# A change to a kernel

A Trainium2 kernel in raw Bass. Each change is traced through the code before it is run; then its result is given, and at the end why.

## The inputs

From the reference program:

~~~python
D_MODEL = 1024
BATCH = 1
SEQ = 256
DEPTH = 2
RET_HEADS = 4
RET_QK_DIM = 128
RET_V_DIM = 256
MLSTM_HEADS = 4
MLSTM_QK_DIM = 128
MLSTM_V_DIM = 256
CONV_WIDTH = 4
CHUNK = 128
D_FF = -(-8 * D_MODEL // (3 * 256)) * 256
ROPE_BASE = 10000.0
NORM_EPS = 1e-5
DEEPNORM_ALPHA = (2 * DEPTH) ** 0.25
DEEPNORM_BETA = (8 * DEPTH) ** -0.25
RET_QK = RET_HEADS * RET_QK_DIM
RET_V = RET_HEADS * RET_V_DIM
ML_QK = MLSTM_HEADS * MLSTM_QK_DIM
ML_V = MLSTM_HEADS * MLSTM_V_DIM
IN_SIZES = (RET_QK, RET_QK, RET_V, RET_V, 2 * ML_QK, ML_V, ML_V, MLSTM_HEADS, MLSTM_HEADS, D_MODEL, D_MODEL)
IN_BETA = (1.0, 1.0, DEEPNORM_BETA, 1.0, 1.0, DEEPNORM_BETA, 1.0, 1.0, 1.0, 1.0, 1.0)
IN_OFFSETS = tuple(int(o) for o in np.cumsum(IN_SIZES)[:-1])
D_IN = int(sum(IN_SIZES))
HEAD_DIM = 64
D_MIX = D_MODEL
N_HEADS_TOTAL = D_MIX // HEAD_DIM
N_HEADS_DIL = N_HEADS_TOTAL // 2
N_LRU_BLOCKS = N_HEADS_TOTAL // 4
N_HEADS_SB = N_HEADS_TOTAL // 4
W_DIL = N_HEADS_DIL * HEAD_DIM
def setup_inputs(seed=0):
    out = dict(first_inputs(seed))
    for name, value in second_inputs(seed + 1).items():
        if name != "x":
            out[name + "_2"] = value
    return out
def setup_inputs(seed=0):
    import zlib
    import numpy as np
    out = dict(_drawn_inputs(seed))
    spreads = {}
    factors = {'b_merge': 8.0,
     'conv_b': 8.0,
     'ret_norm_g': 8.0,
     'mlstm_norm_g': 8.0,
     'norm_gain_2': 4.582,
     'conv_b_2': 3.469,
     'gate_a_b_2': 33.561,
     'gate_x_b_2': 22.343}
    for name, (base, spread) in spreads.items():
        noise = np.random.default_rng([zlib.crc32(name.encode()), seed]).standard_normal(out[name].shape)
        drawn = base * np.exp(spread * noise) if base else spread * noise
        out[name] = __import__('jax').numpy.asarray(drawn.astype(out[name].dtype))
    for name, factor in factors.items():
        out[name] = (out[name] * factor).astype(out[name].dtype)
    return out
~~~

## The kernel

This version passes the check below. Parts that the changes do not touch are left out, as marked.

~~~python
from contextlib import ExitStack
import numpy as np
import concourse.bass as bass
from concourse import mybir
F32 = mybir.dt.float32
F32R = mybir.dt.float32r
ALU = mybir.AluOpType
ACT = mybir.ActivationFunctionType
AX = mybir.AxisListType
P = 128
S = 256
D = 1024
DEPTH = 2
# ... lines 14 to 19 left out
RMS_EPS = 1e-6
NEG = -1.0e30
KU = 4
# ... lines 23 to 34 left out
PAR = {}
# ... lines 36 to 77 left out
def units_of(A):
    out = []
    def cols(w, c0, n, skew=0):
# ... lines 81 to 83 left out
        while k0 < ks:
            nk = ks % KU if ks % KU and k0 == ks - 3 * KU - ks % KU else KU
# ... lines 86 to 109 left out
    for l in range(DEPTH):
# ... lines 111 to 118 left out
B1 = ("mv0", "mv1", "gate", "mqk0", "mqk1", "rv0", "rv1", "rq", "rk", "ga0", "ga1", "gb0", "gb1", "rg0", "rg1", "mo0", "mo1",
      "yr0", "yr1", "ym0", "ym1", "out0", "out1", "ff0", "ff1", "ff2", "ff3", "ff4", "ff5", "ff6", "ff7", "ff8", "ff9", "ff10",
      "dn0", "dn1")
B2 = ("q", "k", "av", "ag", "cqk", "b", "cvg", "o0", "o1")
AUX1 = ("gt", "gm", "gb", "d0", "d1", "d2", "d3", "s0", "s1", "v00", "v01", "s2", "v10", "v11", "s3", "v20", "v21", "v30", "v31",
        "tq0", "tq1", "tk0", "tk1", "rs0", "rs1", "rp0", "rs2", "rp1", "rs3", "rp2", "rp3",
        "or0", "or1", "or2", "or3", "om0", "om1", "om2", "om3", "xa00", "xa01", "xa10", "xa11", "f00", "f01", "f10", "f11",
        "xb00", "xb01", "xb10", "xb11")
AUX2 = ("r00", "r01", "r10", "r11", "S0", "S1", "S2", "S3", "T0", "T1", "S4", "S5", "V0", "T2", "T3", "S6", "S7", "V1", "T4", "T5",
        "V2", "c0", "c1", "T6", "T7", "c2", "c3", "V3", "l0", "l1", "k0", "k1", "k2", "k3", "p0", "p1",
        "x00", "x01", "x10", "x11")
SIDE1 = {
    "mqk0": ((), ("gt",), ("ls1",), ("conv 0 0", "ls2")),
    "mqk1": (("conv 0 1",), ("conv 0 2", "gm"), ("conv 0 3", "scan"), ("conv 1 0", "gb")),
    "rv0": (("conv 1 1", "d 0", "d 1"), ("conv 1 2", "d 2"), ("conv 1 3", "d 3"), ("silu",)),
    "rv1": ((), ("s 0",), ("s 1", "v 0 0"), ("v 0 1",)),
    "rq": (("s 2", "v 1 0"), ("v 1 1",), ("s 3", "v 2 0"), ("v 2 1",)),
    "rk": (("v 3 0",), ("v 3 1",), ("hm1", "tq 0"), ("tq 1", "hm2")),
    "ga0": ((), (), ("tk 0",), ("tk 1",)),
# ... lines 138 to 143 left out
SIDE2 = {
# ... lines 145 to 149 left out
    "o0": (("cg", "l3"), ("sp 0", "l4")),
    "o1": (("sp 1", "l5"), ()),
}
YPOS = {0: 0, 1: 1, 2: 2, 3: 3, 6: 4, 7: 5, 4: 6, 5: 7}
def tables(units):
    at, end, half, n, h, u = {}, {}, {}, 0, 0, 0
    for l in range(DEPTH):
        for name in B1:
            at[name, l], n = n, n + 1
            u += 1 if name == "gate" else 5 if (name, l) == ("mv0", 0) else 6 if name in ("dn0", "dn1") else 2
            end[name, l] = u
            if name in ("out1", "ff0", "ff1", "dn1") or (l == 1 and name in ("mv0", "mv1")):
                h += 1
                half[name, l] = h
    for l in range(DEPTH):
        for name in B2:
            at[name, l], n = n, n + 1
            u += 2
            end[name, l] = u - 1 + (name == "o1") if name in ("o0", "o1") else u
            if name == "o0":
                end[name, l] = u + 1
            if name == "o1":
                end[name, l] = u
            if name in ("q", "k", "o0", "o1"):
                h += 1
                half[name, l] = h
    assert u == len(units)
    aux, n = {}, 0
    for l in range(DEPTH):
        for name in AUX1:
            aux[name, l], n = n, n + 1
    for l in range(DEPTH):
        for name in AUX2:
            if (l, name[0]) != (1, "x"):
                aux["2" + name, l], n = n, n + 1
    return at, end, half, aux
def program(nc, A, out):
    units = units_of(A)
    NU = len(units)
    AT, END, HALF, AUX = tables(units)
    raw_at, cum = [16] * HEAD, [0] * RAW
    for u in range(HEAD, NU):
# ... lines 192 to 194 left out
    with top:
        def sb(name, shape, dt=F32, ctx=top):
            return ctx.enter_context(nc.sbuf_tensor(name, shape, dt))
        def sem(name):
            return top.enter_context(nc.semaphore(name))
        cst = sb("cst", [P, NCST])
        par = sb("par", [P, DEPTH, NPAR])
# ... lines 202 to 206 left out
        X = sb("X", [P, 2, D])
        xh = sb("xh", [P, 8, S], F32R)
        xl = sb("xl", [P, 8, S], F32R)
        rows2 = sb("rows2", [P, D])
# ... lines 211 to 243 left out
        with ExitStack() as areas:
            a4 = lambda n, s, d=F32: sb(n, s, d, areas)
            yh, yl = a4("yh", [P, 8, S], F32R), a4("yl", [P, 8, S], F32R)
# ... lines 247 to 251 left out
            xc = a4("xc", [P, 2, S])
# ... lines 253 to 258 left out
            ee = sb("ee", [P, H, 384], F32, areas)
        ps = [top.enter_context(nc.psum_tensor(f"ps{i}", [P, 512], F32)) for i in range(8)]
        s_raw = [sem(f"s_raw{i}") for i in range(RAW)]
        s_first = [sem(f"s_first{u}") for u in range(HEAD)]
        s_hi, s_lo, s_used, s_half = sem("s_hi"), sem("s_lo"), sem("s_used"), sem("s_half")
# ... lines 264 to 271 stand in the diff
        s_vec, s_act = sem("s_vec"), sem("s_act")
        s_abs, s_exp, s_logf, s_gcol, s_gbias = sem("s_abs"), sem("s_exp"), sem("s_logf"), sem("s_gcol"), sem("s_gbias")
        s_dec, s_conv, s_mqk, s_vstat, s_mvar, s_mstd = (
            sem("s_dec"), sem("s_conv"), sem("s_mqk"), sem("s_vstat"), sem("s_mvar"), sem("s_mstd"))
        s_rot, s_rstat, s_rvar, s_rsd, s_gated, s_sph = (
            sem("s_rot"), sem("s_rstat"), sem("s_rvar"), sem("s_rsd"), sem("s_gated"), sem("s_sph"))
        s_mixed, s_mixh, s_mix, s_gate, s_ffm, s_hidh, s_hid, s_hbias = (
            sem("s_mixed"), sem("s_mixh"), sem("s_mix"), sem("s_gate"), sem("s_ffm"), sem("s_hidh"), sem("s_hid"), sem("s_hbias"))
        s_rope, s_den, s_prob, s_silu, s_yraw, s_yh, s_y = (
            sem("s_rope"), sem("s_den"), sem("s_prob"), sem("s_silu"), sem("s_yraw"), sem("s_yh"), sem("s_y"))
        s_ln, s_tail, s_stick, s_conv2, s_lra, s_lre, s_lrv, s_lrs = (
            sem("s_ln"), sem("s_tail"), sem("s_stick"), sem("s_conv2"), sem("s_lra"), sem("s_lre"), sem("s_lrv"), sem("s_lrs"))
        def C(name, a=0, b=None, rows_=P):
            o, n = CST[name]
            return cst[0:rows_, o + a:o + (n if b is None else b)]
        def R(name, l, a=0, b=None, rows_=P):
            o, n = PAR[name]
# ... lines 289 to 294 stand in the diff
        def main(name, l):
            g = AT[name, l]
            return ps[2 * (g % 2)], ps[2 * (g % 2) + 1]
        def freed(name, l, t):
            g = AT[name, l]
            gates = sum(g > AT["gate", i] for i in range(DEPTH)) if g % 2 == AT["gate", 0] % 2 and t == 1 else 0
            return s_free[2 * (g % 2) + t], g // 2 - gates
        def done(name, l, t=1):
            return (s_half, HALF[name, l]) if t == 0 and (name, l) in HALF else (s_used, END[name, l])
        def aux(name, l):
            i = AUX[name, l]
            return ps[4 + i % 4], s_fill[i % 4], s_drain[i % 4], i // 4
        xT = hml[:, :, :].rearrange("p t c -> p (t c)").rearrange("p (k c) -> p k c", k=8)
        xTsrc = A["xT"].rearrange("(k p) c -> p k c", p=P)
        st6 = small[:, 0:24].rearrange("p (t c s) -> p t c s", t=2, c=2)
        mv2 = small[:, 24:28].rearrange("p (t s) -> p t s", t=2)
        rsd = small[:, 28:30]
# ... lines 312 to 327 left out
        xn = lambda t: sg2[:, 4 * t:4 * t + 4, :].rearrange("p k t -> p (k t)")
# ... lines 329 to 331 left out
        def weights(r, u):
            nk, n = units[u][:2]
# ... lines 334 to 347 left out
        def sync(sp):
            for u in range(NU):
                nk, n, parts, _ = units[u]
                dst = source(u)[:, 0:nk * n].rearrange("p (k c) -> p k c", k=nk)
                if u >= HEAD + RAW:
                    sp.wait_ge(s_lo, 2 * (u - RAW + 1))
                if u in (0, 2, 3):
                    q = max(u - 1, 0)
                    k0, n_ = FIRST[q]
                    sp.dma_start(xT[:, k0:k0 + n_, :], xTsrc[:, k0:k0 + n_, :]).then_inc(s_xT[q], 16)
                for src, c0, w in parts:
                    sp.dma_start(dst[:, :, c0:c0 + w], src).then_inc(landed(u), 16)
                if u == 5:
                    sp.dma_start(par[:, :, :], A["par"].rearrange("l p n -> p l n")).then_inc(s_par, 16)
                if u == 7:
                    sp.dma_start(cst[:, :], A["cst"]).then_inc(s_cst, 16)
                if u == 18:
# ... lines 365 to 371 stand in the diff
            def power(o, in_, n, before, v, after):
                pool.wait_ge(before, v)
                pool.tensor_tensor(o, in_, C("mhalf", 0, n), ALU.pow).then_inc(after, 1)
            def layer_rows(g, b, l):
                pool.dma_start(rows[:, 0, :], A[g][l:l + 1, :].partition_broadcast(P)).then_inc(s_row, 16)
                pool.dma_start(rows[:, 1, :], A[b][l:l + 1, :].partition_broadcast(P)).then_inc(s_row, 16)
            pool.memset(gb[:, 0, :], 1.0).then_inc(s_warm, 1)
            pool.wait_ge(s_cst, 16)
            pool.dma_start(gw[:, :, :], A["gw"][0:4].rearrange("n p c -> p n c")).then_inc(s_gw, 16)
            for l in range(DEPTH):
# ... lines 382 to 385 left out
                for t in range(2):
                    power(rsd[:, t:t + 1], rsd[:, t:t + 1], 1, s_var, 4 * l + t + 1, s_rstd)
                pool.wait_ge(s_xn, 8 * l + 4)
                layer_rows("ln2_g", "ln2_b", l)
                if l == DEPTH - 1:
                    pool.dma_start(rows2[:, :], A["norm_gain"][0:1, :].partition_broadcast(P)).then_inc(s_row2, 16)
                for t in range(2):
                    power(rsd[:, t:t + 1], rsd[:, t:t + 1], 1, s_var, 4 * l + 2 + t + 1, s_rstd)
                    if l == DEPTH - 1:
                        power(rsd[:, t:t + 1], rsd[:, t:t + 1], 1, s_ms, t + 1, s_rms)
            for l in range(DEPTH):
                pool.wait_ge(s_rm, 4 * l + 4)
                gain = A["norm_gain"][l + 1:l + 2, :] if l < DEPTH - 1 else A["final_gain"][0:1, :]
                pool.dma_start(rows2[:, :], gain.partition_broadcast(P)).then_inc(s_row2, 16)
                if l == 1:
                    _, _, drained, n = aux("2l1", 0)
                    pool.wait_ge(drained, n + 1)
                    pool.dma_start(gw[:, :, :], A["gw"][4:8].rearrange("n p c -> p n c")).then_inc(s_gw, 16)
                for t in range(2):
                    power(rsd[:, t:t + 1], rsd[:, t:t + 1], 1, s_ms, 2 * l + 2 + t + 1, s_rms)
        def tensor(pe):
# ... lines 407 to 418 left out
            def open_bank(name, l, t):
                free, v = freed(name, l, t)
                if v > 0:
                    pe.wait_ge(free, v)
                return main(name, l)[t]
            def open_aux(name, l):
                bank, fill, drained, n = aux(name, l)
                if n > 0:
                    pe.wait_ge(drained, n)
                return bank, fill
            def aux_done(name, l):
                _, _, drained, n = aux(name, l)
                pe.wait_ge(drained, n + 1)
            def main_done(name, l, t):
                free, v = freed(name, l, t)
                pe.wait_ge(free, v + 1)
# ... lines 435 to 437 left out
            def x_whole(v):
                def ready(k):
# ... lines 440 to 447 left out
            def x_part(v):
                def ready(k, t):
# ... lines 450 to 452 left out
            def tok3(o, lh, ll, k, t, h_, l_, start):
                mm(o, lh[:, k, tok_half(t)], h_, start)
                mm(o, lh[:, k, tok_half(t)], l_, False)
                return mm(o, ll[:, k, tok_half(t)], h_, False)
# ... lines 457 to 460 left out
            def group(plan, steps, name, l, nu, lh, ll, ready, mode):
                banks = [open_bank(name, l, t) for t in range(2)]
                k, slot = 0, 0
                for i in range(nu):
                    u, nk, h_, l_ = take()
# ... lines 466 to 482 left out
            def half_k(t, bank, lh, ll, ready, k, unit, last, mid=None, mid_at=2):
                u, nk, h_, l_ = unit
# ... lines 485 to 495 left out
            def by_half(name, l, head, tail, lh, ll, ready, mid, mid_at=3):
                k = 0
                for i in range(head):
                    unit = take()
                    for t in range(2):
                        bank = open_bank(name, l, t) if i == 0 else main(name, l)[t]
                        half_k(t, bank, lh, ll, ready, k, unit, False)
                    k += unit[1]
                last = [take() for _ in range(tail)]
                for t in range(2):
                    bank = main(name, l)[t] if head else open_bank(name, l, t)
                    kt = k
                    for unit in last:
                        end = unit is last[-1]
                        half_k(t, bank, lh, ll, ready, kt, unit, end, mid if t == 1 and end else None, mid_at)
                        kt += unit[1]
            def pair(a, b, l, ready, after, third, fifth):
# ... lines 513 to 520 left out
                last = take()
# ... lines 522 to 533 left out
            def gate(l):
                bank = open_bank("gate", l, 0)
                u, nk, h_, l_ = take()
# ... lines 537 to 617 left out
            def gated_ready(tag, l):
                def ready(k):
# ... lines 620 to 622 left out
            def mix_ready(l):
                def ready(k, t=0):
# ... lines 625 to 627 left out
            def hidden_ready(l):
                def ready(k, t=0):
# ... lines 630 to 749 left out
            def lru_gates(l):
# ... lines 751 to 753 left out
                pe.wait_ge(s_gw, 16 * (l + 1))
# ... lines 755 to 761 left out
            def values_and_gates(l):
                bv, bg = open_bank("cvg", l, 0), open_bank("cvg", l, 1)
                for n in range(2):
                    u, nk, h_, l_ = take()
                    pe.wait_ge(s_lo, 2 * u + 2)
                    for kk in range(nk):
                        k = KU * n + kk
                        for t in range(2):
                            tok3(bv[:, 256 * t:256 * t + 256], xh, xl, k, t, h_[:, kk, 0:256], l_[:, kk, 0:256], k == 0 and t == 0)
                        for j in range(2):
                            cs = slice(256 + P * j, 384 + P * j)
                            r = col3(bg[:, S * j:S * j + S], xh, xl, k, h_[:, kk, cs], l_[:, kk, cs], k == 0 and j == 0)
                        if kk == nk - 1:
                            r.then_inc(s_used, 1)
# ... lines 776 to 779 left out
            def project(l, turn_first):
                for c in range(2):
                    name = f"o{c}"
                    bank = [open_bank(name, l, t) for t in range(2)]
                    u, nk, h_, l_ = take()
                    pe.wait_ge(s_lo, 2 * u + 2)
                    for k in range(4):
                        if c == 0:
                            y_ready(l, k)
                        for t in range(2):
                            r = tok3(bank[t][:, :], yh, yl, k, t, h_[:, k, :], l_[:, k, :], k == 0)
                        if k == 3:
                            r.then_inc(s_used, 1)
                        if k % 2 == 1:
# ... lines 794 to 799 stand in the diff
                            if t == 0 and k0 == 4:
                                pe.wait_ge(s_lo, 2 * u + 2)
                            for k in (k0, k0 + 1):
                                if t == 0 and c == 0:
                                    y_ready(l, k)
                                r = tok3(main(f"o{c}", l)[t][:, :], yh, yl, k, t, h_[:, k - 4, :], l_[:, k - 4, :], False)
                            if k0 == 6:
                                r.then_inc(s_half if t == 0 else s_used, 1)
                                if t == 1 and c == 0:
                                    turn_first()
            for l in range(DEPTH):
                tag, at = ("xb", 1) if l == 0 else ("2x", 0)
                one = lambda name, mode: group(SIDE2, steps2, name, l, 2, xh, xl, x_whole(4 + l), mode)
                pair("q", "k", l, x_part(4 + l), lambda: turn_x(at, tag, 1, 4 * l, xn(1), s_rm), nothing, nothing)
# ... lines 814 to 818 left out
                project(l, nothing if l == DEPTH - 1 else lambda: turn_x(0, "2x", 0, 4, xn(0), s_rm))
            assert use == NU
        def scalar(act):
# ... lines 822 to 827 left out
            def highs(upto):
                nonlocal high
                while high < min(upto, NU):
# ... lines 831 to 833 left out
                    if u >= RING:
                        act.wait_ge(s_used, u - RING + 1)
                    if units[u][1] == 8:
                        hi, _, src = gate_columns_of(u)
                        act.activation(hi, src, ACT.Copy).then_inc(s_hi, 1)
                    else:
                        act.activation(stretch(wh, u, 0, m), source(u)[:, 0:m], ACT.Copy).then_inc(s_hi, 1)
# ... lines 841 to 844 left out
            def own(r):
                nonlocal count
                count += 1
                r.then_inc(s_act, 1)
                act.wait_ge(s_act, count)
            def main_full(name, l, t=1):
                act.wait_ge(*done(name, l, t))
# ... lines 852 to 865 left out
            def split_x(tag, l, t, v):
                for q in range(2):
                    bank, fill, drained, n = aux(f"{tag}{t}{q}", l)
                    act.wait_ge(fill, n + 1)
                    act.activation(xh[:, 4 * q:4 * q + 4, tok_half(t)], bank[:, :].rearrange("p (k t) -> p k t", k=4), ACT.Copy).then_inc(s_xh, 1)
# ... lines 871 to 874 left out
            def copy_mv(l, t, c):
                main_full(f"mv{c}", l, t)
                act.activation(mv[:, t, 2 * c:2 * c + 2, 0:256], main(f"mv{c}", l)[t][:, :].rearrange("p (h d) -> p h d", h=2),
                               ACT.Copy).then_inc(freed_by(f"mv{c}", l, t), 1)
# ... lines 879 to 881 left out
            def floor_of_max(l):
                act.wait_ge(s_gbias, l + 1)
                bank, _, drained, _ = aux("gb", l)
                act.activation(gcol[:, 1, :, :], bank[:, 0:8].rearrange("p (t h) -> p t h", t=2), ACT.Exp).then_inc(drained, 1)
            def decay(l, h):
                _, _, drained, n = aux(f"d{h}", l)
                act.wait_ge(drained, n + 1)
                act.activation(dd_of(h), dd_of(h), ACT.Exp).then_inc(s_dec, 1)
            def conv_bias(l, i, j):
                if j == 0:
                    name, o0 = f"mqk{i}", PAR["convw"][0] + 16 * i
# ... lines 893 to 898 left out
            def silu_qk(l):
                act.preload_act_table_set("silu_and_others")
                free, v = freed("mqk1", l, 1)
                act.wait_ge(free, v + 1)
                act.activation(mqk[:, :, :], mqk[:, :, :], ACT.Silu).then_inc(s_mqk, 1)
            def ml_values(l, h, t):
                bank, _, drained, _ = aux(f"v{h}{t}", l)
# ... lines 906 to 908 left out
                act.activation(hml[:, t, DV * h:DV * h + DV], bank[:, 0:256], ACT.Copy).then_inc(drained, 1)
            def copy_rv(l, c):
                main_full(f"rv{c}", l)
                for t in range(2):
                    act.activation(rv[:, t, col_half(c)], main(f"rv{c}", l)[t][:, :], ACT.Copy).then_inc(freed_by(f"rv{c}", l, t), 1)
            def ret_turn(l, which, t):
                bank, fill, drained, n = aux(f"t{which}{t}", l)
                act.wait_ge(fill, n + 1)
                dst = rqT if which == "q" else rkT
                act.activation(dst[:, :, tok_half(t)], bank[:, :].rearrange("p (h c) -> p h c", h=4), ACT.Copy).then_inc(drained, 1)
            def ret_values(l, h):
                bank, _, drained, _ = aux(f"rp{h}", l)
                act.wait_ge(s_rstat, 4 * l + h + 1)
                act.activation(hret[:, :, DV * h:DV * h + DV], bank[:, :].rearrange("p (t d) -> p t d", t=2), ACT.Copy).then_inc(drained, 1)
# ... lines 923 to 932 left out
            def out_gate(l, i):
                name = ("rg0", "rg1", "mo0", "mo1")[i]
                main_full(name, l)
                for t in range(2):
                    if i:
                        act.wait_ge(s_gated, 8 * l + 2 * (i - 1) + t + 1)
                    bank, free = main(name, l)[t], freed_by(name, l, t)
                    if i < 2:
                        act.activation(tmp[t][:, :], bank[:, :], ACT.Silu).then_inc(free, 1)
                    else:
                        act.activation(tmp[t][:, :], bank[:, :], ACT.Tanh, scale=0.5).then_inc(free, 1)
            def spread(l, tag, kp, dst, gain):
                bank, fill, _, n = aux(f"{tag}{kp}", l)
                act.wait_ge(fill, n + 1)
                for k2 in range(2):
                    k = 2 * kp + k2
                    r = act.activation(dst[:, k, :], bank[:, S * k2:S * k2 + S], ACT.Copy, scale=R(gain, l, k, k + 1))
                r.then_inc(s_sph, 1)
            def mix_high(l, c):
                act.wait_ge(s_mixed, 2 * l + c + 1)
                act.activation(mxh[:, 4 * c:4 * c + 4, :], ga[:, 4 * c:4 * c + 4, :], ACT.Copy).then_inc(s_mixh, 1)
            def first_ff(l, j, t):
                main_full(f"ff{j}", l, t)
                if j == 1:
                    free, v = freed("ff0", l, t)
                    act.wait_ge(free, v + 1)
                act.activation(tmp[t][:, 0:256], main(f"ff{j}", l)[t][:, 0:256], ACT.Silu).then_inc(s_gate, 1)
            def hidden_turn(l, j, t):
                bank, fill, drained, n = aux(f"f{j}{t}", l)
                act.wait_ge(fill, n + 1)
                act.activation(hdh[:, 2 * j:2 * j + 2, tok_half(t)], bank[:, 0:256].rearrange("p (k t) -> p k t", k=2), ACT.Copy).then_inc(s_hidh, 1)
            def hidden(l, j):
                name = f"ff{j}"
                main_full(name, l)
                a_, b_ = tmp[(2 * j) % 4], tmp[(2 * j + 1) % 4]
                if j >= 4:
                    act.wait_ge(s_hid, 9 * l + j - 3)
                act.activation(a_[:, :], main(name, l)[0][:, :], ACT.Silu).then_inc(freed_by(name, l, 0), 1)
# ... lines 971 to 981 stand in the diff
                    highs(use - 1 + RING)
                take(tail)
                highs(use - tail + RING)
                evac(0)
                for i in range(tail):
                    if i == tail - 1:
                        mid()
                    highs(use - tail + i + 1 + RING)
                evac(1)
# ... lines 991 to 1004 left out
            for q, (k0, n) in enumerate(FIRST):
                act.wait_ge(s_xT[q], 16)
                act.activation(xh[:, k0:k0 + n, :], xT[:, k0:k0 + n, :], ACT.Copy).then_inc(s_xh, (1, 1, 2)[q])
# ... lines 1008 to 1015 left out
            for l in range(DEPTH):
                one = lambda name, evac=None, nu=2, quiet=False: group(SIDE1, name, l, nu, evac, quiet)
                if l == 0:
                    for c in range(2):
                        one(f"mv{c}", lambda: [copy_mv(l, t, c) for t in range(2)], 2 if c else 5)
                    act.wait_ge(s_par, 16)
# ... lines 1022 to 1033 left out
                for n, (dst, o0) in enumerate(((ga, 0), (gb, 8))):
                    for b in range(2):
                        one(f"{'gb' if n else 'ga'}{b}", lambda: merge_gate(l, dst, f"{'gb' if n else 'ga'}{b}", 4 * b, o0))
# ... lines 1037 to 1043 left out
                by_half("out1", l, 0, 2, lambda t: None, lambda: split_x("xa", l, 0, 2 * l + 1))
                pair(lambda t: first_ff(l, 0, t), lambda t: first_ff(l, 1, t), l, lambda: split_x("xa", l, 1, 2 * l + 1),
                     lambda: hidden_turn(l, 0, 0), lambda: hidden_turn(l, 0, 1))
                for j in range(2, 11):
                    one(f"ff{j}", lambda: hidden(l, j))
                one("dn0", None, 6, True)
# ... lines 1050 to 1056 stand in the diff
                act.activation(qk2[:, t, 0:8, :], main("q", l)[t][:, :].rearrange("p (h d) -> p h d", h=8), ACT.Copy,
                               scale=-0.125).then_inc(freed_by("q", l, t), 1)
            def copy_k(l, t):
                main_full("k", l, t)
                act.activation(qk2[:, t, 8:16, :], main("k", l)[t][:, :].rearrange("p (h d) -> p h d", h=8), ACT.Copy).then_inc(freed_by("k", l, t), 1)
            def rope_turn(l, c):
                for t in range(2):
                    bank, fill, drained, n = aux(f"2r{c}{t}", l)
                    act.wait_ge(fill, n + 1)
                    act.activation(qkT[:, 4 * c:4 * c + 4, tok_half(t)], bank[:, :].rearrange("p (g c) -> p g c", g=4), ACT.Copy).then_inc(drained, 1)
            def dil_exp(l, pr):
                for h in (2 * pr, 2 * pr + 1):
                    _, _, drained, n = aux(f"2S{h}", l)
                    act.wait_ge(drained, n + 1)
                    for t, (a, z) in enumerate(spans):
                        k = 2 * h + t
                        r = act.activation(tp[h % 4][:, a:z], tp[h % 4][:, a:z], ACT.Exp, bias=dmin[:, k:k + 1], scale=-1.0,
                                           accum_out=dden[:, k:k + 1])
                    r.then_inc(s_den, 1)
            def dil_turn(l, pr):
                for hh in range(2):
                    bank, fill, drained, n = aux(f"2T{2 * pr + hh}", l)
                    act.wait_ge(fill, n + 1)
                    act.activation(probT[hh], bank[:, 0:384], ACT.Copy).then_inc(drained, 1)
            def y_high(k):
                act.activation(yh[:, k, :], sg2[:, k, :], ACT.Copy).then_inc(s_yh, 1)
            def dil_out(l, pr):
                _, _, drained, n = aux(f"2V{pr}", l)
                act.wait_ge(drained, n + 1)
                y_high(pr)
            def copy_av(l):
                main_full("av", l)
                for t in range(2):
                    act.activation(av[:, t, :], main("av", l)[t][:, :], ACT.Copy).then_inc(freed_by("av", l, t), 1)
            def tanh_half(k, bank):
                act.activation(sg2[:, k:k + 2, :].rearrange("p k t -> p (k t)"), bank[:, :], ACT.Tanh, scale=0.5).then_inc(s_silu, 1)
# ... lines 1093 to 1096 left out
            def copy_cqk(l):
                main_full("cqk", l)
                for b in range(2):
                    act.activation(cqk[:, 2 * b:2 * b + 2, :].rearrange("p k t -> p (k t)"), main("cqk", l)[b][:, :], ACT.Copy).then_inc(
                        freed_by("cqk", l, b), 1)
            def stick_exp(l, g):
                _, _, drained, n = aux(f"2c{2 * g}", l)
                act.wait_ge(drained, n + 1)
                _, _, drained, n = aux(f"2c{2 * g + 1}", l)
# ... lines 1106 to 1113 left out
            def stick_weights(l, g):
                for h in (2 * g, 2 * g + 1):
                    _, _, drained, n = aux(f"2k{h}", l)
                    act.wait_ge(drained, n + 1)
                    act.activation(zz[:, h, :], zz[:, h, :], ACT.Exp).then_inc(s_stick, 1)
            def stick_out(l, g):
                _, _, drained, n = aux(f"2p{g}", l)
                act.wait_ge(drained, n + 1)
                y_high(6 + g)
            def lru_in(l):
# ... lines 1124 to 1126 left out
                o0 = PAR["convw2"][0]
                for j in range(2):
                    r = act.activation(xc[:, j, :], b0[:, S * j:S * j + S], ACT.Identity, bias=R("convb2", l, j, j + 1),
                                       scale=par[:, l, o0 + 4 * j + 3:o0 + 4 * j + 4])
# ... lines 1131 to 1144 left out
            def lru_root(l):
# ... lines 1146 to 1148 left out
                act.activation(lr[2][:, :, :], lr[2][:, :, :], ACT.Exp, scale=0.5).then_inc(s_lrs, 1)
# ... lines 1150 to 1154 left out
            def stick_gate(l):
                main_full("cvg", l)
                bv, bg = main("cvg", l)
                act.activation(cv[:, :, :], bv[:, :].rearrange("p (t c) -> p t c", t=2), ACT.Copy).then_inc(freed_by("cvg", l, 0), 1)
# ... lines 1159 to 1162 left out
            for l in range(DEPTH):
# ... lines 1164 to 1181 left out
                take(2)
                highs(use - 2 + RING)
                for t in range(2):
                    if t == 1:
# ... lines 1186 to 1193 stand in the diff
                for step in plan.get(name, ((),) * 12)[i]:
                    kind, *at = step.split()
                    if kind in steps:
                        steps[kind](l, *map(int, at))
                lows(high)
            def lows(upto):
                nonlocal low
                while low < min(upto, limit, NU):
                    u = low
                    nk, n = units[u][:2]
                    a = nk // 2 * n if halved == u else 0
# ... lines 1205 to 1208 left out
                    else:
                        dve.tensor_tensor(stretch(wl, u, a, nk * n), source(u)[:, a:nk * n], f32(stretch(wh, u, a, nk * n)),
                                          ALU.subtract).then_inc(s_lo, 1 if a else 2)
                    low += 1
            def first_half_low():
                nonlocal halved, limit
                u = low
                if u < high:
                    nk, n = units[u][:2]
# ... lines 1218 to 1229 left out
            def own(r):
                nonlocal count
                count += 1
                r.then_inc(s_vec, 1)
                return count
            def after(n):
                dve.wait_ge(s_vec, n)
            def main_full(name, l, t=1):
                dve.wait_ge(*done(name, l, t))
            def freed_by(name, l, t):
                return freed(name, l, t)[0]
            def main_done(name, l, t):
                free, v = freed(name, l, t)
                dve.wait_ge(free, v + 1)
            def aux_full(name, l):
                bank, fill, drained, n = aux(name, l)
                dve.wait_ge(fill, n + 1)
                return bank, drained
# ... lines 1248 to 1293 left out
            def running_max(l):
# ... lines 1295 to 1300 left out
                bank, _ = aux_full("gb", l)
# ... lines 1302 to 1309 left out
            def conv_tap(l, i, j):
                if j == 0:
                    return
                name, o0, tap, s = f"mqk{i}", PAR["convw"][0] + 16 * i, 3 - j, j
# ... lines 1314 to 1317 left out
                for m in range(4):
                    o, x_ = mqk[:, 4 * i + m, s:S], main(name, l)[m // 2][:, S * (m % 2):S * (m % 2) + S - s]
# ... lines 1320 to 1330 left out
            def ml_values(l, h, t):
                bank, _ = aux_full(f"v{h}{t}", l)
                k = 2 * h + t
                dve.bn_stats(small[:, 96 + 6 * k:102 + 6 * k], bank[:, 0:256]).then_inc(s_vstat, 1)
            def ml_variance(l):
# ... lines 1336 to 1339 left out
                _, _, drained, n = aux("v31", l)
# ... lines 1341 to 1355 left out
            def rotate(l, which):
                name = "r" + which
                main_full(name, l)
                for t in range(2):
# ... lines 1360 to 1364 left out
                    x_ = bank[:, :].rearrange("p (h c) -> p h c", c=64)
# ... lines 1366 to 1375 left out
                    dve.tensor_tensor(b4_[:, :, 1, :], a4_[:, :, 1, :], b4_[:, :, 1, :], ALU.add).then_inc(s_rot, 1)
            def ret_scores(l, h):
                bank, drained = aux_full(f"rs{h}", l)
# ... lines 1379 to 1381 left out
            def ret_values(l, h):
                bank, _ = aux_full(f"rp{h}", l)
# ... lines 1384 to 1387 left out
            def ret_variance(l):
# ... lines 1389 to 1392 left out
                dve.tensor_scalar(rstd8, rva[:, :, 1], LN_EPS, None, ALU.add).then_inc(s_rvar, 1)
            def ret_normal(l):
                dve.wait_ge(s_rsd, l + 1)
                after(own(dve.scalar_tensor_tensor(out=rneg, in0=rva[:, :, 0], scalar=-1.0, in1=rstd8, op0=ALU.mult, op1=ALU.mult)))
                _, _, drained, n = aux("rp3", l)
# ... lines 1398 to 1402 left out
            def out_gate(l, i):
                name = ("rg0", "rg1", "mo0", "mo1")[i]
                for t in range(2):
# ... lines 1406 to 1411 left out
                    else:
                        dve.scalar_tensor_tensor(out=o, in0=tmp[t][:, :], scalar=1.0, in1=o, op0=ALU.add, op1=ALU.mult).then_inc(s_gated, 1)
            def spread(l, tag, kp, hi, lo, gain, v):
                bank, drained = aux_full(f"{tag}{kp}", l)
# ... lines 1416 to 1421 left out
            def merge(l, name, dst, c):
                main_full(name, l)
                for b in range(2):
                    o = dst[:, 4 * c + 2 * b:4 * c + 2 * b + 2, :].rearrange("p k t -> p (k t)")
                    dve.scalar_tensor_tensor(out=o, in0=o, scalar=1.0, in1=main(name, l)[b][:, :], op0=ALU.add,
                                             op1=ALU.mult).then_inc(freed_by(name, l, b), 1)
                if dst is gb:
                    main_done(name, l, 0)
                    main_done(name, l, 1)
                    o, o2 = ga[:, 4 * c:4 * c + 4, :], gb[:, 4 * c:4 * c + 4, :]
                    dve.tensor_tensor(o, o, o2, ALU.add).then_inc(s_mixed, 1)
                    dve.wait_ge(s_mixh, 2 * l + c + 1)
                    dve.tensor_tensor(mxl[:, 4 * c:4 * c + 4, :], o, f32(mxh[:, 4 * c:4 * c + 4, :]), ALU.subtract).then_inc(s_mix, 1)
            def residual(l, name, t, c, a):
                main_full(name, l, t)
                o = X[:, t, col_half(c)]
                dve.scalar_tensor_tensor(out=o, in0=o, scalar=a, in1=main(name, l)[t][:, :], op0=ALU.mult, op1=ALU.add).then_inc(
                    freed_by(name, l, t), 1)
            def first_columns(l, name, a):
                if name == "out0" and l == 0:
                    dve.wait_ge(s_x, 16)
                else:
                    dve.wait_ge(s_xn, 8 * l + 4 * (name == "dn0"))
                for t in range(2):
                    residual(l, name, t, 0, a)
# ... lines 1447 to 1461 stand in the diff
                after(own(dve.bn_stats(st6[:, t, 1, :], X[:, t, 512:1024])))
                after(own(dve.bn_aggr(mv2[:, t, :], st6[:, t, :, :])))
                dve.tensor_scalar(rsd[:, t:t + 1], mv2[:, t, 1:2], eps, None, ALU.add).then_inc(s_var, 1)
                dve.wait_ge(s_row, 32 * n)
                for c in range(2):
                    o = X[:, t, col_half(c)]
                    own(dve.scalar_tensor_tensor(out=o, in0=o, scalar=mv2[:, t, 0:1], in1=rows[:, 0, col_half(c)], op0=ALU.subtract, op1=ALU.mult))
                dve.wait_ge(s_rstd, 2 * n - 1 + t)
                for c in range(2):
                    after(count - 1 + c)
                    o = X[:, t, col_half(c)]
# ... lines 1473 to 1479 stand in the diff
                    aux_full(f"f0{t}", l)
                name = f"ff{j}"
                dve.tensor_tensor(tmp[2 + t][:, 0:256], tmp[t][:, 0:256], main(name, l)[t][:, 256:512], ALU.mult).then_inc(freed_by(name, l, t), 1)
            def hidden_turn(l, j, t):
                bank, drained = aux_full(f"f{j}{t}", l)
# ... lines 1485 to 1487 left out
            def hidden(l, j):
                name = f"ff{j}"
                main_full(name, l)
                main_done(name, l, 0)
                a_, b_ = tmp[(2 * j) % 4], tmp[(2 * j + 1) % 4]
                dve.tensor_tensor(b_[:, :], a_[:, :], main(name, l)[1][:, :], ALU.mult).then_inc(freed_by(name, l, 1), 1)
# ... lines 1494 to 1496 left out
            def by_half(name, l, head, tail, evac, mid):
                for i in range(head):
                    take()
                    lows(high)
                    highs(use - 1 + RING)
                    lows(high)
                for i in range(tail):
                    take()
                    lows(high)
                    highs(use - 1 - i + RING)
                evac(0)
                lows(high)
                for i in range(tail - 1):
                    lows(high)
                    highs(use - tail + i + 1 + RING)
                mid()
                raise_high(use + RING)
                first_half_low()
                evac(1)
                lows(high)
# ... lines 1517 to 1545 left out
            def before_layers():
                dve.wait_ge(s_par, 16)
# ... lines 1548 to 1636 left out
            def silu_end(l, name, b, k, n):
                dve.wait_ge(s_silu, 4 * l + n)
                v = sg2[:, k:k + 2, :].rearrange("p k t -> p (k t)")
                dve.scalar_tensor_tensor(out=v, in0=v, scalar=1.0, in1=main(name, l)[b][:, :], op0=ALU.add, op1=ALU.mult).then_inc(
# ... lines 1641 to 1645 left out
            def stick_scores(l, g):
                for h in (2 * g, 2 * g + 1):
                    bank, drained = aux_full(f"2c{h}", l)
                    dve.scalar_tensor_tensor(out=zz[:, h, :], in0=bank[:, 0:384], scalar=0.125, in1=C("negs"), op0=ALU.mult,
                                             op1=ALU.add).then_inc(drained, 1)
            def stick_tail(l, g):
                dve.wait_ge(s_ln, 2 * l + g + 1)
                dve.scalar_tensor_tensor(out=fe[g], in0=fz[g], scalar=0.0, in1=fe[g], op0=ALU.max, op1=ALU.add).then_inc(s_tail, 1)
            def stick_sums(l, g):
                for h in (2 * g, 2 * g + 1):
                    bank, drained = aux_full(f"2k{h}", l)
                    dve.tensor_tensor(zz[:, h, :], zz[:, h, :], bank[:, 0:384], ALU.subtract).then_inc(drained, 1)
            def stick_out(l, g):
                bank, drained = aux_full(f"2p{g}", l)
                y_out(l, 6 + g, bank[:, 0:S], drained)
            def lru_in(l):
                dve.wait_ge(s_conv2, l + 1)
                o0, b0 = PAR["convw2"][0], main("b", l)[0]
# ... lines 1664 to 1672 left out
            def lru_log(l):
                for name in ("2l0", "2l1"):
                    _, _, drained, n = aux(name, l)
# ... lines 1676 to 1680 left out
            def lru_power(l):
# ... lines 1682 to 1684 left out
                dve.tensor_scalar(flat(lr[2]), flat(lr[2]), 1e-36, None, ALU.max).then_inc(s_lrv, 1)
# ... lines 1686 to 1697 left out
            for l in range(DEPTH):
# ... lines 1699 to 1719 left out
                if l == 0:
                    dve.wait_ge(s_xn, 16)
                for t in range(2):
                    if t == 1:
                        if l < DEPTH - 1:
                            split_x("2x", 0, 0, 5)
# ... lines 1726 to 1736 stand in the diff
        block.scalar(scalar)
        block.vector(vector)
        block.tensor(tensor)
_INS = ["w_in", "w_proj_ret", "w_proj_mlstm", "w_out", "ln1_g", "ln1_b", "w_gate_up", "w_down", "ln2_g", "ln2_b", "w_in_2", "w_out_2"]
def layout(inputs):
    a = {n: np.ascontiguousarray(inputs[n]) for n in _INS}
    g = {n: np.asarray(v) for n, v in inputs.items()}
    a["x"] = np.ascontiguousarray(g["x"].reshape(S, D))
    a["xT"] = np.ascontiguousarray(g["x"].reshape(S, D).T)
    a["norm_gain"] = np.ascontiguousarray(g["norm_gain_2"])
    a["final_gain"] = np.ascontiguousarray(g["final_gain_2"].reshape(1, D))
    par = np.zeros((DEPTH, P, NPAR), np.float32)
# ... lines 1749 to 1751 left out
    col = lambda v: v.reshape(DEPTH, -1, P).transpose(0, 2, 1)
    tap = lambda v: v.reshape(DEPTH, 4, -1, P).transpose(0, 3, 2, 1).reshape(DEPTH, P, -1)
# ... lines 1754 to 1758 left out
    put("bif", np.tile(np.concatenate([g["b_if"], np.zeros((DEPTH, 8), np.float32)], 1), (1, 8))[:, :, None])
# ... lines 1760 to 1783 left out
~~~

## The check

Each version is built for the chip and then run in the instruction-level simulator with its race detector on. The run must end, and the outputs must be finite and agree with the reference within bounds. A version can fail by a data race, a semaphore race, a deadlock, NaN or inf, wrong values, a read of memory that it has not written, or a refusal by the build. The simulator fills memory that was never written with NaN and refuses most reads of bytes that still belong to an earlier tile.

## Change 1, to the kernel above

~~~diff
--- before.py
+++ after.py
@@ -264,8 +264,8 @@
         s_free = [sem(f"s_free{i}") for i in range(4)]
         s_fill = [sem(f"s_fill{i}") for i in range(4)]
         s_drain = [sem(f"s_drain{i}") for i in range(4)]
-        s_cst, s_par, s_x, s_warm, s_gw, s_row, s_row2, s_out = (
-            sem(n) for n in ("s_cst", "s_par", "s_x", "s_warm", "s_gw", "s_row", "s_row2", "s_out"))
+        s_cst, s_par, s_x, s_warm, s_gw, s_row, s_row2, s_out, s_third, s_last = (
+            sem(n) for n in ("s_cst", "s_par", "s_x", "s_warm", "s_gw", "s_row", "s_row2", "s_out", "s_third", "s_last"))
         s_xT = [sem(f"s_xT{q}") for q in range(3)]
         s_xh, s_xl, s_xn, s_rm = sem("s_xh"), sem("s_xl"), sem("s_xn"), sem("s_rm")
         s_var, s_rstd, s_sq, s_ms, s_rms = sem("s_var"), sem("s_rstd"), sem("s_sq"), sem("s_ms"), sem("s_rms")
@@ -289,6 +289,7 @@
             return par[0:rows_, l, o + a:o + (n if b is None else b)]
         ident = C("ident")
         f32 = lambda ap: ap.bitcast(F32)
+        end_of_all = lambda l, t: l == DEPTH - 1 and t == 1
         flat = lambda a: a[:, :, :].rearrange("p k t -> p (k t)")
         tok_half = lambda t: slice(P * t, P * t + P)
         col_half = lambda c: slice(512 * c, 512 * c + 512)
@@ -365,7 +366,10 @@
                     sp.dma_start(X[:, :, :], A["x"].rearrange("(t p) c -> p t c", p=P)).then_inc(s_x, 16)
             for t in range(2):
                 for c in range(2):
-                    sp.wait_ge(s_rm, 4 * 2 + 2 * t + c + 1)
+                    if t == 1 and c == 0:
+                        sp.wait_ge(s_last, 2)
+                    else:
+                        sp.wait_ge(s_rm, 4 * 2 + 2 * t + c + (t == 0))
                     sp.dma_start(out[P * t:P * t + P, col_half(c)], xn(t)[:, col_half(c)]).then_inc(s_out, 16)
             sp.wait_ge(s_out, 64)
         def gpsimd(pool):
@@ -794,6 +798,13 @@
                             side(SIDE2, steps2, l, name, k // 2)
                 last = [take(), take()]
                 for t in range(2):
+                    if end_of_all(l, t):
+                        for c, a, z in ((0, 0, 512), (1, 0, 256), (1, 256, 512)):
+                            u, nk, h_, l_ = last[c]
+                            for k in range(4, 8):
+                                r = tok3(main(f"o{c}", l)[t][:, a:z], yh, yl, k, t, h_[:, k - 4, a:z], l_[:, k - 4, a:z], False)
+                            r.then_inc(s_third if (c, a) == (1, 0) else s_used, 1)
+                        continue
                     for k0 in (4, 6):
                         for c in range(2):
                             u, nk, h_, l_ = last[c]
@@ -971,11 +982,9 @@
                 free, v = freed(name, l, 1)
                 act.wait_ge(free, v + 1)
                 act.activation(hdh[:, 2 * j:2 * j + 2, :].rearrange("p k t -> p (k t)"), b_[:, :], ACT.Copy).then_inc(s_hidh, 1)
-            def squares(t, v, waits):
-                for c in range(2):
-                    act.wait_ge(*waits[c])
-                    r = act.activation(xn(t)[:, col_half(c)], X[:, t, col_half(c)], ACT.Square, accum_out=st6[:, t, c, 0:1])
-                r.then_inc(s_sq, 1)
+            def squares(t, ready, value, rest):
+                act.wait_ge(ready, value)
+                act.activation(rest, X[:, t, 0:512], ACT.Square, scale=D ** -0.5, accum_out=st6[:, t, 0, 0:1]).then_inc(s_sq, 1)
             def by_half(name, l, head, tail, evac, mid):
                 for i in range(head):
                     take()
@@ -1050,7 +1059,7 @@
                 if l == 0:
                     by_half("dn1", l, 4, 2, lambda t: None, lambda: split_x("xb", l, 0, 2))
                 else:
-                    by_half("dn1", l, 3, 3, lambda t: squares(t, 4, [(s_xn, 12 + 2 * t + c + 1) for c in range(2)]),
+                    by_half("dn1", l, 3, 3, lambda t: squares(t, s_xn, 12 + 2 * t + 1, xn(t)[:, 0:512]),
                             lambda: split_x("xb", l, 0, 4))
             def copy_q(l, t):
                 main_full("q", l, t)
@@ -1186,8 +1195,12 @@
                         if l < DEPTH - 1:
                             split_x("2x", 0, 0, 5)
                         highs(use + RING)
-                    waits = [(freed(f"o{c}", l, t)[0], freed(f"o{c}", l, t)[1] + 1) for c in range(2)]
-                    squares(t, 5 + l, waits)
+                    free, v = freed("o0", l, t)
+                    squares(t, free, v + 1, flat(xc) if end_of_all(l, t) else xn(t)[:, 0:512])
+                    if end_of_all(l, t):
+                        act.wait_ge(s_last, 1)
+                        act.wait_ge(s_rms, 6)
+                        act.activation(xn(t)[:, 0:512], xn(t)[:, 0:512], ACT.Copy, scale=rsd[:, t:t + 1]).then_inc(s_last, 1)
         def vector(dve):
             use, low, high, limit, count, halved = 0, 0, 0, NU, 0, -1
             def side(plan, l, name, i):
@@ -1447,15 +1460,38 @@
                 for t in range(2):
                     main_done(name, l, t)
                     own(dve.bn_stats(st6[:, t, 0, :], X[:, t, 0:512]))
-            def mean_square(t, n):
+            def square_sum(x_, start_, sum_):
+                return dve.tensor_tensor_reduce(x_[0], x_[1], x_[1], 1.0 / D, start_, ALU.mult, ALU.add, sum_)
+            def mean_square(t, n, x_ready):
+                x_ready()
+                after(own(square_sum((xn(t)[:, 512:1024], X[:, t, 512:1024]), RMS_EPS, rsd[:, t:t + 1])))
                 dve.wait_ge(s_sq, n)
-                after(own(dve.tensor_tensor(rsd[:, t:t + 1], st6[:, t, 0, 0:1], st6[:, t, 1, 0:1], ALU.add)))
-                dve.tensor_scalar(rsd[:, t:t + 1], rsd[:, t:t + 1], 1.0 / D, RMS_EPS, ALU.mult, ALU.add).then_inc(s_ms, 1)
+                dve.tensor_tensor(rsd[:, t:t + 1], st6[:, t, 0, 0:1], rsd[:, t:t + 1], ALU.add).then_inc(s_ms, 1)
                 dve.wait_ge(s_row2, 16 * ((n + 1) // 2))
                 dve.wait_ge(s_rms, n)
                 for c in range(2):
                     dve.scalar_tensor_tensor(out=xn(t)[:, col_half(c)], in0=X[:, t, col_half(c)], scalar=rsd[:, t:t + 1], in1=rows2[:, col_half(c)],
                                              op0=ALU.mult, op1=ALU.mult).then_inc(s_rm, 1)
+            def last_rows(l):
+                o, x_, gain, bank = xn(1), X[:, 1, :], rows2, main("o1", l)[1]
+                residual(l, "o0", 1, 0, 1.0)
+                main_done("o0", l, 1)
+                dve.wait_ge(s_row2, 48)
+                dve.tensor_tensor(o[:, 0:512], x_[:, 0:512], gain[:, 0:512], ALU.mult).then_inc(s_last, 1)
+                dve.wait_ge(s_third, 1)
+                after(own(dve.tensor_tensor(x_[:, 512:768], x_[:, 512:768], bank[:, 0:256], ALU.add)))
+                n = own(square_sum((o[:, 768:1024], x_[:, 512:768]), RMS_EPS, rsd[:, 1:2]))
+                own(dve.tensor_tensor(o[:, 512:768], x_[:, 512:768], gain[:, 512:768], ALU.mult))
+                after(n)
+                dve.wait_ge(s_sq, 6)
+                own(dve.tensor_tensor(st6[:, 1, 1, 0:1], st6[:, 1, 0, 0:1], rsd[:, 1:2], ALU.add))
+                main_full("o1", l, 1)
+                after(own(dve.tensor_tensor(x_[:, 768:1024], x_[:, 768:1024], bank[:, 256:512], ALU.add)))
+                square_sum((o[:, 768:1024], x_[:, 768:1024]), st6[:, 1, 1, 0:1], rsd[:, 1:2]).then_inc(s_ms, 1)
+                dve.wait_ge(s_rms, 6)
+                dve.tensor_scalar(o[:, 512:768], o[:, 512:768], rsd[:, 1:2], None, ALU.mult)
+                dve.scalar_tensor_tensor(out=o[:, 768:1024], in0=x_[:, 768:1024], scalar=rsd[:, 1:2], in1=gain[:, 768:1024],
+                                         op0=ALU.mult, op1=ALU.mult).then_inc(s_rm, 1)
             def normal(l, name, t, a, eps, n):
                 residual(l, name, t, 1, a)
                 main_done(name, l, t)
@@ -1473,7 +1509,7 @@
                     dve.scalar_tensor_tensor(out=o, in0=o, scalar=rsd[:, t:t + 1], in1=rows[:, 1, col_half(c)], op0=ALU.mult,
                                              op1=ALU.add).then_inc(s_xn, 1)
                 if n == 4:
-                    mean_square(t, t + 1)
+                    mean_square(t, t + 1, lambda: dve.wait_ge(s_xn, 12 + 2 * t + 2))
             def first_ff(l, j, t):
                 dve.wait_ge(s_gate, 4 * l + 2 * j + t + 1)
                 if j == 1:
@@ -1726,11 +1762,14 @@
                         lows(high)
                         highs(use - 1 + RING)
                         raise_high(use + RING)
+                    if end_of_all(l, t):
+                        last_rows(l)
+                        continue
                     for c in range(2):
                         residual(l, f"o{c}", t, c, 1.0)
                     if t == 1:
                         first_half_low()
-                    mean_square(t, 2 * l + 2 + t + 1)
+                    mean_square(t, 2 * l + 2 + t + 1, lambda: main_done(f"o1", l, t))
         block = top.enter_context(nc.Block())
         block.sync(sync)
         block.gpsimd(gpsimd)
~~~

### Trace

1. Hunks in order.
- Semaphores `s_third`, `s_last` added.
- `end_of_all(l, t)` added, true only for l=1, t=1.
- Sync: output DMA waits change for t=1 (`s_last`, `s_rm`).
- PE `project`: at end_of_all the tail for t=1 becomes three pieces: o0 bank columns 0:512, o1 bank 0:256, o1 bank 256:512; increments `s_used`, `s_third`, `s_used`.
- ACT `squares`: squares only `X[:, t, 0:512]`, scaled, accumulator to `st6[:, t, 0, 0:1]`, `s_sq`.
- dn1 call: waits `s_xn` 12+2t+1.
- ACT block-2 call: waits on o0's `s_free`; at the end dumps into `flat(xc)`, then rescales `xn(1)[:, 0:512]`.
- DVE: `square_sum`, new `mean_square` with `x_ready`, new `last_rows`.
- Callers of `mean_square`; `last_rows` replaces residuals at end_of_all.

2. Counts. `s_rm`: `mean_square` adds 2 per call. Calls n=1,2 give 4; n=3,4 give 8; n=5 (l=1, t=0) gives 9, 10; `last_rows` gives 11. Sync waits t=0: 8+0+c+1 = 9, 10; t=1, c=1: 8+2+1+0 = 11; t=1, c=0: `s_last` 2. Pool waits `s_rm` 4, 8. All are met. `s_last`: DVE raises it to 1; ACT waits 1, then raises it to 2, so the two increments are ordered. `s_ms`: five from `mean_square`, the sixth from the last `square_sum`; Pool waits 2·1+2+1+1 = 6 and raises `s_rms` to 6. `s_sq`: six `squares` calls, wait 6. `s_row2`: DMAs after ln2 at l=1, then twice in block 2: 48. The counts agree.

3. `s_used` in `project`, t=1. The old loop gave `s_used` at k0=6 for c=0 and c=1; the new one gives it for (0,0) and (1,256): two again. `end["o0"]` = u+1 taken after `u += 2`, so with U the count before o0 it is U+3; `end["o1"]` = U+4. Heads give U+1, U+2; the pieces give U+3, U+4. `residual(l, "o0", 1, ...)` waits U+3, `main_full("o1", l, 1)` waits U+4. The skipped waits (`s_lo`, `y_ready`) are all under `t == 0`, and `turn_first` is `nothing` at l=1. All three pieces pass `start=False` and add onto the head's sums on their own columns.

4. Deadlock check at the end. ACT: waits o0 free (DVE residual), squares (`s_sq` 6), waits `s_last` 1, `s_rms` 6. DVE: residual, `s_row2` 48, `s_last` 1, `s_third`, `s_sq` 6, `s_used` U+4, `s_ms` 6, `s_rms` 6. Pool needs only `s_ms` 6. PE's pieces wait on nothing. `freed_by("o1", 1, 1)` is no longer incremented, and o1 of l=1 is the last name in `AT`, so no printed wait needs it. No cycle forms.

5. Values in `mean_square`. ACT computes func(scale·in), so Square with D^-0.5 = 1/32 sums x²/1024 over columns 0:512. `square_sum` is written to give RMS_EPS plus the sum of x²/D over 512:1024; the Trainium skill does not say how this builder orders its arguments. The add gives mean square plus eps. In `last_rows`: rsd = eps + part 512:768, `st6[:,1,1,0]` = ACT part + rsd, final sum seeded with it over 768:1024. The sum is complete.

6. Ordering in `mean_square`. Is X[:, t, 512:1024] finished? In block 1, `s_xn` 12+2t+2 (14, 16) is the c=1 write of that t. In block 2, `main_done("o1", l, t)` waits the residual's own increment. Is `rsd` free to overwrite? Its last readers are the two `s_xn` instructions, closed by the same wait; in block 2 the earlier readers are the `s_rm` instructions of the previous call, many waited instructions back. ACT writes `xn(t)[:, 0:512]`, DVE writes 512:1024: disjoint. The final writes to xn follow `s_sq` n and `after(own(...))`. The add reads `rsd` after `after(own(square_sum))`. These close.

7. `flat(xc)`: `xc` is [P, 2, S], 512 columns, matching `X[:, 1, 0:512]`. It is only written here. Its earlier readers are in the lru steps, whose lines are left out, as are the areas that share its bytes.

8. SBUF ordering in `last_rows`. `main_done("o0", l, 1)` orders the residual before the gain product on `x_[:, 0:512]`; ACT reads the same bytes, read against read. ACT's in-place scale follows `s_last` 1 and `s_rms` 6. Let the add at 512:768 be count a, waited. n = a+1, the gain product a+2, `after(n)`, the `st6` add a+3, the add at 768:1024 a+4, waited, which covers a+2 and a+3 before the second `square_sum` reads `st6[:,1,1,0:1]`. `s_rms` 6 follows `s_ms` 6, so the dump into `o[:, 768:1024]` is complete before the last write there. The `tensor_scalar` on `o[:, 512:768]` carries no increment; the DMA waits `s_rm` 11 on the next DVE instruction. The Trainium skill ("PSUM — Partial Sum Buffer") calls the VectorE queue strict FIFO and says attached updates fire on completion, so this stands as a lesser doubt.

9. PSUM in `last_rows`. `main("o1", 1)[1]` is one of the `ps` tensors, [P, 512] fp32: 2048 bytes per partition, one whole bank. PE order at t=1:
- piece (0,0,512): 12 matmuls into o0's bank, `s_used`;
- piece (1,0,256): 12 matmuls into bank columns 0:256, `s_third` = 1;
- piece (1,256,512): 12 matmuls into the same bank, columns 256:512, `s_used` U+4.

DVE: `dve.wait_ge(s_third, 1)`, then `tensor_tensor(x_[:, 512:768], x_[:, 512:768], bank[:, 0:256], ALU.add)`. Is that read kept apart from the third piece's writes? The read waits only on `s_third`; `main_full("o1", l, 1)` comes five instructions later. On PE the third piece follows the second in the same `for` loop with no wait between them, so nothing makes it wait for the read either. Both cover all 128 partitions, so all four quadrants. The Trainium skill ("PSUM — Partial Sum Buffer") states that a TensorE write and a VectorE read on one bank and quadrant collide even on disjoint columns, and that guarding goes by bank, not by address. The read of columns 0:256 and the writes to 256:512 are unordered on every schedule: a bank conflict.

10. The remaining PSUM reads. The o0 residual reads its bank after U+3, and no later matmul writes that bank. `bank[:, 256:512]` is read after U+4, the last matmul. Each has one PSUM input and an SBUF output, which is legal. No SBUF or PSUM space is added.

11. Weighing. Semaphore counts, the wait graph and the arithmetic close. The operand form of `tensor_tensor_reduce` rests on nothing printed, and the uncounted `tensor_scalar` comes later and is doubtful only. The one fault shown by the printed lines is step 9: DVE reads `bank[:, 0:256]` after `s_third` while PE's third piece writes `[:, 256:512]` of the same bank with no ordering. It is met near the end of the run, before the output DMAs for t=1. The forecast is a data race reported as a PSUM bank conflict.

Verdict before the run: it fails with a data race (chance of passing: 17 in 100).

### Result

The version failed with a data race.

~~~text
PsumBankConflict: PSUM bank conflict (core 0): DVE READ(ps3) and the earlier PE WRITE(ps3) both use PSUM bank 3, partitions 0-31, and nothing orders them: the earlier instruction is PE instruction #7327 and engine DVE is only synchronized with PE instructions through #7315.
Prior Instruction I-12143 :  PE Matmult out=[dt.float32@ps3_set+256:[[512, 128], [1, 256]]] in=[dt.float32r@wh0_set+1792:[[2112, 128], [1, 256]], dt.float32r@yl_set+1920:[[2048, 128], [1, 128]]] start_tensor_calc=False stop_tensor_calc=False tile_size=(128, 128) tile_position=(0, 0)  update:S[s_used]++1
Current Instruction I-3684 : DVE TensorTensor wait:S[s_third]>=1 out=[dt.float32@X_set+1536:[[2048, 128], [1, 256]]] in=[dt.float32@X_set+1536:[[2048, 128], [1, 256]], dt.float32@ps3_set:[[512, 128], [1, 256]]] op=AluOpType.add  update:S[s_vec]++1
~~~

## Trying a fix

Step 9 found it. The DVE read of ps3 waits `s_third` 1, which reaches only PE #7315; #7327, with `s_used`, ends the 12 matmuls at ps3+256. The third piece can wait for that read; adding on ps3's head sums, it cannot simply change bank.

~~~diff
--- before.py
+++ after.py
@@ -801,4 +801,6 @@
                     if end_of_all(l, t):
                         for c, a, z in ((0, 0, 512), (1, 0, 256), (1, 256, 512)):
+                            if a == 256:
+                                pe.wait_ge(s_third, 2)
                             u, nk, h_, l_ = last[c]
                             for k in range(4, 8):
@@ -1480,5 +1482,6 @@
                 dve.tensor_tensor(o[:, 0:512], x_[:, 0:512], gain[:, 0:512], ALU.mult).then_inc(s_last, 1)
                 dve.wait_ge(s_third, 1)
-                after(own(dve.tensor_tensor(x_[:, 512:768], x_[:, 512:768], bank[:, 0:256], ALU.add)))
+                dve.tensor_tensor(x_[:, 512:768], x_[:, 512:768], bank[:, 0:256], ALU.add).then_inc(s_third, 1)
+                dve.wait_ge(s_third, 2)
                 n = own(square_sum((o[:, 768:1024], x_[:, 512:768]), RMS_EPS, rsd[:, 1:2]))
                 own(dve.tensor_tensor(o[:, 512:768], x_[:, 512:768], gain[:, 512:768], ALU.mult))
~~~

PE raises `s_third` to 1, DVE reads and raises it to 2, and only then does PE write columns 256:512. The read needs nothing from the third piece, so no cycle forms, and `n` still comes from `own`. The square sum and gain product may still run beside the last matmuls. What remains is a fault that the conflict hid: the operand form of `tensor_tensor_reduce`, or bytes shared with `xc`. Passing is likely. Chance of passing: 85 in 100.

The patched version passed the check.

The run confirms that the patch cures the fault, in the simulator; the patched version was not run on a chip. PE's third piece now waits until DVE has read the second piece, so the overlap of that one add with the last 12 matmuls is given up. The early read and the three-piece split stay. In the simulator the passing check also clears the two risks named in the forecast, `tensor_tensor_reduce` and `xc`.

## Why change 1 failed

The deciding rule comes from the Trainium skill ("PSUM — Partial Sum Buffer"): two engines must be kept apart by bank and quadrant, even on disjoint columns. That page reports a collision error and wrong read data for this pairing, so on a chip the run would end in that error, with wrong data likely, when the two overlap (not run). In the passing kernel `residual` read the bank only after `main_full`.

The trace in hindsight. The forecast was right, and by the real cause. Step 9 decided it. One count in step 9 is false: `main_full("o1", l, 1)` "comes five instructions later"; five statements stand between the read and that wait, but only three of them are DVE compute instructions (`square_sum`, the gain product, the `st6` add), and with the waits, the one in `after(own(...))` included, six instructions stand there.

Step 5 rested on a guess at the argument order of `tensor_tensor_reduce`; steps 4 and 7 rested partly on left-out lines. The patched version leaves `square_sum`, the `flat(xc)` dump and the uncounted `tensor_scalar` of step 8 as they were, so the check accepts all three in the simulator; on a chip they are not run.

To carry over. When a matmul group is cut into column pieces so that another engine can read the first piece early, check which bank each piece writes. A semaphore on one piece does not protect a read while later matmuls still write other columns of the same bank and quadrant.
